# Scheduling changes on the Scalar, Vector and Tensor engines: weight splits spread over the attention jobs, residual sums signalled per token tile, and square-root table preparation before the later norms

A Trainium2 kernel in raw Bass, reviewed for correctness before it was run.

## The reference

~~~python
import jax, jax.numpy as jnp
from jax import lax
import numpy as np
D_MODEL = 1024
BATCH = 1
SEQ = 256
DEPTH = 2
ROPE_THETA = 10000.0
Q_BLOCK = 128
NORM_EPS = 1e-6
SUBLN_EPS = 1e-5
DA_HEAD_DIM = 64
DA_V_DIM = 2 * DA_HEAD_DIM
DA_WIDTH = D_MODEL // 2
DA_HEADS = DA_WIDTH // DA_V_DIM
MLA_V_DIM = 128
MLA_WIDTH = D_MODEL - DA_WIDTH
MLA_HEADS = MLA_WIDTH // MLA_V_DIM
MLA_Q_RANK = D_MODEL // 4
MLA_KV_RANK = D_MODEL // 8
MLA_NOPE_DIM = 64
MLA_ROPE_DIM = 32
MLA_QK_DIM = MLA_NOPE_DIM + MLA_ROPE_DIM
MIX_WIDTH = DA_WIDTH + MLA_WIDTH
IN_SIZES = (
    DA_HEADS * 2 * DA_HEAD_DIM,
    DA_HEADS * 2 * DA_HEAD_DIM,
    DA_HEADS * DA_V_DIM,
    MLA_Q_RANK,
    MLA_KV_RANK,
    MLA_ROPE_DIM,
)
IN_COLS = sum(IN_SIZES)
IN_SPLITS = [int(v) for v in np.cumsum(IN_SIZES)[:-1]]
FF_DENSE = 2816
N_EXPERTS = 8
TOP_K = 2
FF_EXPERT = (7 * D_MODEL) // 2
N_DENSE = (DEPTH + 1) // 2
N_MOE = DEPTH // 2
kernel_name = "hybrid_diffattn_mla_moe_encoder"
def rmsnorm(x, g, eps=NORM_EPS):
    xf = x.astype(jnp.float32)
    y = xf * lax.rsqrt(jnp.mean(xf * xf, axis=-1, keepdims=True) + eps)
    return (y * g.astype(jnp.float32)).astype(x.dtype)
def rope_tables(positions, dim):
    inv = 1.0 / (ROPE_THETA ** (jnp.arange(0, dim, 2, dtype=jnp.float32) / dim))
    ang = positions.astype(jnp.float32)[..., None] * inv
    return jnp.cos(ang), jnp.sin(ang)
def apply_rope(x, cos, sin):
    extra = x.ndim - 3
    shp = cos.shape[:2] + (1,) * extra + cos.shape[-1:]
    c, s = cos.reshape(shp), sin.reshape(shp)
    xf = x.astype(jnp.float32)
    half = x.shape[-1] // 2
    x1, x2 = xf[..., :half], xf[..., half:]
    return jnp.concatenate([x1 * c - x2 * s, x1 * s + x2 * c], axis=-1).astype(x.dtype)
def map_query_blocks(fn, q):
    b, s = q.shape[:2]
    nb = s // Q_BLOCK
    qb = jnp.moveaxis(q.reshape((b, nb, Q_BLOCK) + q.shape[2:]), 1, 0)
    out = lax.map(fn, qb)
    out = jnp.moveaxis(out, 0, 1)
    return out.reshape((b, s) + out.shape[3:])
def diff_attention(q, k, v, lam):
    scale = DA_HEAD_DIM ** -0.5
    kf = k.astype(jnp.float32)
    vf = v.astype(jnp.float32)
    def block(qb):
        s = jnp.einsum('bqhcd,bkhcd->bhcqk', qb.astype(jnp.float32), kf) * scale
        p = jax.nn.softmax(s, axis=-1)
        w = p[:, :, 0] - lam * p[:, :, 1]
        return jnp.einsum('bhqk,bkhd->bqhd', w, vf)
    return map_query_blocks(block, q)
def softmax_attention(q, k, v, scale):
    kf = k.astype(jnp.float32)
    vf = v.astype(jnp.float32)
    def block(qb):
        s = jnp.einsum('bqhd,bkhd->bhqk', qb.astype(jnp.float32), kf) * scale
        p = jax.nn.softmax(s, axis=-1)
        return jnp.einsum('bhqk,bkhd->bqhd', p, vf)
    return map_query_blocks(block, q)
def swiglu(h, w_gate, w_up, w_down):
    return (jax.nn.silu(h @ w_gate) * (h @ w_up)) @ w_down
def moe_swiglu(h, router, w_gate, w_up, w_down):
    b, s, d = h.shape
    t = h.reshape(b * s, d)
    logits = (t @ router).astype(jnp.float32)
    top_v, top_i = lax.top_k(logits, TOP_K)
    gates = jax.nn.softmax(top_v, axis=-1)
    combine = jnp.sum(jax.nn.one_hot(top_i, N_EXPERTS, dtype=jnp.float32)
                      * gates[..., None], axis=1)
    y = jnp.zeros((b * s, d), jnp.float32)
    for e in range(N_EXPERTS):
        ye = swiglu(t, w_gate[e], w_up[e], w_down[e]).astype(jnp.float32)
        y = y + combine[:, e:e + 1] * ye
    return y.reshape(b, s, d).astype(h.dtype)
def setup_inputs(seed: int = 0) -> dict:
    key = jax.random.key(seed)
    ks = jax.random.split(key, 24)
    f32 = jnp.float32
    def nrm(k, shape, fan_in):
        return jax.random.normal(k, shape, f32) * (fan_in ** -0.5)
    def gain(k, shape):
        return 1.0 + 0.01 * jax.random.normal(k, shape, f32)
    return {
        "x": jax.random.normal(ks[0], (BATCH, SEQ, D_MODEL), f32),
        "positions": jnp.tile(jnp.arange(SEQ, dtype=jnp.int32)[None, :], (BATCH, 1)),
        "w_in": nrm(ks[1], (DEPTH, D_MODEL, IN_COLS), D_MODEL),
        "w_out": nrm(ks[2], (DEPTH, MIX_WIDTH, D_MODEL), MIX_WIDTH),
        "norm_mix": gain(ks[3], (DEPTH, D_MODEL)),
        "norm_ffn": gain(ks[4], (DEPTH, D_MODEL)),
        "da_lambda_q1": 0.1 * jax.random.normal(ks[5], (DEPTH, DA_HEAD_DIM), f32),
        "da_lambda_k1": 0.1 * jax.random.normal(ks[6], (DEPTH, DA_HEAD_DIM), f32),
        "da_lambda_q2": 0.1 * jax.random.normal(ks[7], (DEPTH, DA_HEAD_DIM), f32),
        "da_lambda_k2": 0.1 * jax.random.normal(ks[8], (DEPTH, DA_HEAD_DIM), f32),
        "da_subln": gain(ks[9], (DEPTH, DA_V_DIM)),
        "mla_q_norm": gain(ks[10], (DEPTH, MLA_Q_RANK)),
        "mla_w_uq": nrm(ks[11], (DEPTH, MLA_Q_RANK, MLA_HEADS * MLA_QK_DIM), MLA_Q_RANK),
        "mla_kv_norm": gain(ks[12], (DEPTH, MLA_KV_RANK)),
        "mla_w_ukv": nrm(ks[13], (DEPTH, MLA_KV_RANK, MLA_HEADS * (MLA_NOPE_DIM + MLA_V_DIM)), MLA_KV_RANK),
        "ffn_w_gate": nrm(ks[14], (N_DENSE, D_MODEL, FF_DENSE), D_MODEL),
        "ffn_w_up": nrm(ks[15], (N_DENSE, D_MODEL, FF_DENSE), D_MODEL),
        "ffn_w_down": nrm(ks[16], (N_DENSE, FF_DENSE, D_MODEL), FF_DENSE),
        "moe_router": nrm(ks[17], (N_MOE, D_MODEL, N_EXPERTS), D_MODEL),
        "moe_w_gate": nrm(ks[18], (N_MOE, N_EXPERTS, D_MODEL, FF_EXPERT), D_MODEL),
        "moe_w_up": nrm(ks[19], (N_MOE, N_EXPERTS, D_MODEL, FF_EXPERT), D_MODEL),
        "moe_w_down": nrm(ks[20], (N_MOE, N_EXPERTS, FF_EXPERT, D_MODEL), FF_EXPERT),
        "norm_final": gain(ks[21], (D_MODEL,)),
    }
def reference(x, positions, w_in, w_out, norm_mix, norm_ffn,
              da_lambda_q1, da_lambda_k1, da_lambda_q2, da_lambda_k2, da_subln,
              mla_q_norm, mla_w_uq, mla_kv_norm, mla_w_ukv,
              ffn_w_gate, ffn_w_up, ffn_w_down,
              moe_router, moe_w_gate, moe_w_up, moe_w_down, norm_final):
    b, s, _ = x.shape
    cos_da, sin_da = rope_tables(positions, DA_HEAD_DIM)
    cos_ml, sin_ml = rope_tables(positions, MLA_ROPE_DIM)
    for l in range(DEPTH):
        h = rmsnorm(x, norm_mix[l])
        proj = h @ w_in[l]
        da_q, da_k, da_v, c_q, c_kv, k_rope = jnp.split(proj, IN_SPLITS, axis=-1)
        da_q = apply_rope(da_q.reshape(b, s, DA_HEADS, 2, DA_HEAD_DIM), cos_da, sin_da)
        da_k = apply_rope(da_k.reshape(b, s, DA_HEADS, 2, DA_HEAD_DIM), cos_da, sin_da)
        da_v = da_v.reshape(b, s, DA_HEADS, DA_V_DIM)
        lambda_init = 0.8 - 0.6 * float(np.exp(-0.3 * l))
        lam = (jnp.exp(jnp.sum(da_lambda_q1[l].astype(jnp.float32) * da_lambda_k1[l].astype(jnp.float32)))
               - jnp.exp(jnp.sum(da_lambda_q2[l].astype(jnp.float32) * da_lambda_k2[l].astype(jnp.float32)))
               + lambda_init)
        o_da = diff_attention(da_q, da_k, da_v, lam)
        o_da = rmsnorm(o_da, da_subln[l], SUBLN_EPS) * (1.0 - lambda_init)
        o_da = o_da.reshape(b, s, DA_WIDTH).astype(x.dtype)
        q = (rmsnorm(c_q, mla_q_norm[l]) @ mla_w_uq[l]).reshape(b, s, MLA_HEADS, MLA_QK_DIM)
        q = jnp.concatenate([q[..., :MLA_NOPE_DIM],
                             apply_rope(q[..., MLA_NOPE_DIM:], cos_ml, sin_ml)], axis=-1)
        kv = (rmsnorm(c_kv, mla_kv_norm[l]) @ mla_w_ukv[l]).reshape(
            b, s, MLA_HEADS, MLA_NOPE_DIM + MLA_V_DIM)
        k_nope, v_ml = kv[..., :MLA_NOPE_DIM], kv[..., MLA_NOPE_DIM:]
        k_pe = apply_rope(k_rope[:, :, None, :], cos_ml, sin_ml)
        k = jnp.concatenate([k_nope, jnp.broadcast_to(k_pe, (b, s, MLA_HEADS, MLA_ROPE_DIM))], axis=-1)
        o_ml = softmax_attention(q, k, v_ml, MLA_QK_DIM ** -0.5)
        o_ml = o_ml.reshape(b, s, MLA_WIDTH).astype(x.dtype)
        x = x + jnp.concatenate([o_da, o_ml], axis=-1) @ w_out[l]
        h = rmsnorm(x, norm_ffn[l])
        if l % 2 == 0:
            i = l // 2
            x = x + swiglu(h, ffn_w_gate[i], ffn_w_up[i], ffn_w_down[i])
        else:
            i = l // 2
            x = x + moe_swiglu(h, moe_router[i], moe_w_gate[i], moe_w_up[i], moe_w_down[i])
    return rmsnorm(x, norm_final)
_drawn_inputs = setup_inputs
def setup_inputs(seed=0):
    import zlib
    import numpy as np
    out = dict(_drawn_inputs(seed))
    spreads = {}
    factors = {'norm_ffn': 6.272,
     'da_subln': 4.694,
     'mla_q_norm': 8.0,
     'mla_kv_norm': 8.0,
     'norm_final': 5.486}
    for name, (base, spread) in spreads.items():
        noise = np.random.default_rng([zlib.crc32(name.encode()), seed]).standard_normal(out[name].shape)
        drawn = base * np.exp(spread * noise) if base else spread * noise
        out[name] = __import__('jax').numpy.asarray(drawn.astype(out[name].dtype))
    for name, factor in factors.items():
        out[name] = (out[name] * factor).astype(out[name].dtype)
    return out
~~~

## The kernel before

This version passed the check below.

Parts that the change does not touch are left out, as marked.

~~~python
from contextlib import ExitStack
import numpy as np
import concourse.bass as bass
from concourse import mybir
P = 128
D = 1024
S = 256
TOKS = S // P
KC = D // P
DEPTH = 2
NORM_EPS, SUBLN_EPS = 1e-6, 1e-5
DA_HEADS, DA_DIM, DA_V = 4, 64, 128
DA_COLS = DA_HEADS * 2 * DA_DIM
HALF = DA_DIM // 2
ML_HEADS, NOPE, ROPE, ML_V = 4, 64, 32, 128
ML_QK = NOPE + ROPE
Q_RANK, KV_RANK = 256, 128
ML_Q_COLS = ML_HEADS * ML_QK
KV_HEAD = NOPE + ML_V
KV_COLS = ML_HEADS * KV_HEAD
REST = Q_RANK + KV_RANK + ROPE
IN_COLS = 3 * DA_COLS + REST
FREQS = HALF + ROPE // 2
FF_DENSE, FF_EXPERT = 2816, 3584
EXPERTS = 8
FB = 512
DENSE_STEPS = -(-FF_DENSE // FB)
DENSE_LAST = FF_DENSE - (DENSE_STEPS - 1) * FB
STEPS = FF_EXPERT // FB
UNIT = 1024
TILE_UNITS = 4
SLOTS = 3
MOE_SLOTS = 6
RING = 6
AHEAD = 5
LAYER_UNITS = (4 + 2) * TILE_UNITS
DENSE_UNITS = 2 * TILE_UNITS * DENSE_STEPS + TILE_UNITS * (DENSE_STEPS - 1) + DENSE_LAST // P
DENSE_TILES = 3 * DENSE_STEPS
STEP_UNITS, STEP_TILES = 3 * TILE_UNITS, 3
EXPERT_UNITS, EXPERT_TILES = STEPS * STEP_UNITS, STEPS * STEP_TILES
LAYER_TILES = 6
UNIT0 = (0, LAYER_UNITS + DENSE_UNITS)
TILE0 = (0, LAYER_TILES + DENSE_TILES)
MOE_UNIT, MOE_TILE = UNIT0[1] + LAYER_UNITS, TILE0[1] + LAYER_TILES
DENSE_UNIT, DENSE_TILE = LAYER_UNITS, LAYER_TILES
SHORT_TILE = DENSE_TILE + DENSE_TILES - 1
SHORT_BY = TILE_UNITS - DENSE_LAST // P
PAIR = 2
PAIR_STEPS = (STEPS - 3) // PAIR
assert STEP_UNITS % RING == 0 and STEP_TILES % SLOTS == 0 and PAIR * STEP_TILES % MOE_SLOTS == 0
assert EXPERTS % PAIR == 0 and PAIR * EXPERT_TILES % MOE_SLOTS == 0 and (STEPS - 3) % PAIR == 0
JOBS = 12
DA_JOBS = DA_HEADS * TOKS
TWO_PI = 2 * np.pi
_C1 = float(np.float32(np.round(TWO_PI * 2**7) / 2**7))
_C2 = float(np.float32(np.round((TWO_PI - _C1) * 2**19) / 2**19))
_C3 = float(np.float32(TWO_PI - _C1 - _C2))
PI_DOWN = 3.1415925
NORM_PARTS, HEAD_PARTS = 4, 2
LAYER_PARTS = 2 * NORM_PARTS + HEAD_PARTS
IN_TILES = ((3 * DA_COLS, REST), (0, DA_COLS), (DA_COLS, DA_COLS), (2 * DA_COLS, DA_COLS))
def parts_before(norm):
    return norm // 2 * LAYER_PARTS + norm % 2 * (NORM_PARTS + HEAD_PARTS)
# ... lines 64 to 68 left out
class Place:
# ... lines 70 to 78 left out
    def _dyn(self, n, per_expert, per_step):
# ... lines 80 to 82 left out
        return n
    def used(self, i):
        return self._dyn(self.unit + i + 1, EXPERT_UNITS, STEP_UNITS)
    def ring(self, i):
# ... lines 87 to 110 left out
def encoder(nc, x_in, positions, w_in, w_out, norm_mix, norm_ffn, lq1, lk1, lq2, lk2, da_subln, mla_q_norm, mla_w_uq,
# ... lines 112 to 114 left out
    ALU, ACT, AX = mybir.AluOpType, mybir.ActivationFunctionType, mybir.AxisListType
    with ExitStack() as ctx:
        def sb(name, shape, dt=F32):
            return ctx.enter_context(nc.sbuf_tensor(name, shape, dt))
        def sem(name):
            return ctx.enter_context(nc.semaphore(name))
        TILE = TILE_UNITS * UNIT
# ... lines 122 to 137 left out
        ARENA = 15232
# ... lines 139 to 170 left out
        MOE_AT = 2 * TILE
# ... lines 172 to 174 left out
        MOE_END = MOE_AT + 2 * FB
# ... lines 176 to 231 left out
        psum = ctx.enter_context(nc.psum_tensor("psum", [P, 8, 512], F32))
# ... lines 233 to 250 left out
        lat_sd_ready, lat_ready = sem("lat_sd_ready"), sem("lat_ready")
        lat_turned, cqT_ready, ckT_ready = sem("lat_turned"), sem("cqT_ready"), sem("ckT_ready")
        ml_proj = sem("ml_proj")
        ml_nope, ml_qk = sem("ml_nope"), sem("ml_qk")
        ml_turned, ml_qT, ml_kT = sem("ml_turned"), sem("ml_qT"), sem("ml_kT")
        scored, max_ready, probs_ready, mix_ready = sem("scored"), sem("max_ready"), sem("probs_ready"), sem("mix_ready")
        probs_turned, probsT_ready, pv_ready, o_ready = (sem("probs_turned"), sem("probsT_ready"), sem("pv_ready"),
                                                         sem("o_ready"))
        o_sd_ready = sem("o_sd_ready")
        x_added = sem("x_added")
        angles, sines_ready = sem("angles"), sem("sines_ready")
        dots, lam_exp = sem("dots"), sem("lam_exp")
        vstep, astep = sem("vstep"), sem("astep")
        silu_ready, act_ready = sem("silu_ready"), sem("act_ready")
        act_turned, aT_hi_ready, aT_lo_ready = sem("act_turned"), sem("aT_hi_ready"), sem("aT_lo_ready")
        r_split, routed_ps, router_exp, router_d = sem("r_split"), sem("routed_ps"), sem("router_exp"), sem("router_d")
        mask_ready, ranked_ps, flag_ready, h_hi_ready, h_split = (sem("mask_ready"), sem("ranked_ps"), sem("flag_ready"),
                                                                  sem("h_hi_ready"), sem("h_split"))
        pick_ready, gathered, g_ready = sem("pick_ready"), sem("gathered"), sem("g_ready")
# ... lines 270 to 272 left out
        GATHER_BANKS = (3, 4, 7, 1)
        SCATTER_BANKS = (3, 4, 7, 6)
# ... lines 275 to 290 left out
        def _(sp):
# ... lines 292 to 313 left out
            def load_start():
                sp.dma_start(pos_i[:, :], positions.rearrange("o (t p) -> p (o t)", p=P),
                             allow_slow_non_contiguous=True).then_inc(rope_in, 16)
                sp.dma_start(freq[:, :], freqs.to_broadcast([P, FREQS])).then_inc(rope_in, 16)
                for i, vec in enumerate((lq1, lk1, lq2, lk2)):
# ... lines 319 to 396 left out
        def _(pool):
            pool.memset(ident[:, :], 0.0).then_inc(iotas, 1)
            pool.memset(before[:, :], 1.0).then_inc(iotas, 1)
            pool.memset(ones[:, :], 1.0).then_inc(consts, 1)
            pool.memset(eps_t[:, 0:1], NORM_EPS).then_inc(consts, 1)
            pool.memset(eps_t[:, 1:2], SUBLN_EPS).then_inc(consts, 1)
            pool.wait_ge(iotas, 2)
            pool.affine_select(out=ident[:, :], in_=ident[:, :], compare_op=ALU.not_equal, fill=1.0, base=0,
# ... lines 405 to 407 left out
            pool.iota(slot_no[:, :], pattern=[[1, P]], base=0, channel_multiplier=0,
                      allow_small_or_imprecise_dtypes=True).then_inc(consts, 1)
            pool.iota(expert_no[:, :, :], pattern=[[0, TOKS], [1, EXPERTS]], base=-EXPERTS, channel_multiplier=0,
                      allow_small_or_imprecise_dtypes=True).then_inc(consts, 1)
        CONSTS = 7
        @block.scalar
        def _(sc):
# ... lines 415 to 419 left out
            def high(place, units, cols=FB):
                for i in units:
                    if i % TILE_UNITS == 0:
                        sc.wait_ge(loaded[place.slot(i // TILE_UNITS)], place.loaded(i // TILE_UNITS))
                    if place.unit + i >= RING:
                        sc.wait_ge(unit_used, place.used(i - RING))
                    src = raw[place.slot(i // TILE_UNITS)][:, i % TILE_UNITS * UNIT:(i % TILE_UNITS + 1) * UNIT]
                    dst = w_hi[place.ring(i)][:, :]
                    if cols < FB:
                        src = src.rearrange("p (c n) -> p c n", c=2)[:, :, 0:cols]
                        dst = dst.rearrange("p (c n) -> p c n", c=2)[:, :, 0:cols]
                    sc.activation(dst, src, ACT.Copy).then_inc(hi_ready, 1)
            def norm(k):
                if k:
                    sc.wait_ge(x_added, {1: 2, 2: 3, 3: 5, 4: 6}[k])
                else:
                    sc.wait_ge(x_loaded[0], 16)
                chain(sc.activation(h[:, 0, :], x[:, 0, :], ACT.Square, scale=D ** -0.5, accum_out=mean_sq[:, 0:1]))
                if k == 0:
                    sc.wait_ge(consts, CONSTS)
                sc.wait_ge(sq_ready, k + 1)
                sc.activation(norm_sd[:, :], mean_sq[:, :], ACT.Sqrt, bias=eps_t[:, 0:1]).then_inc(sd_ready, 1)
            def turn(k, first_bank):
                for g in range(4):
                    sc.wait_ge(turned, 4 * k + g + 1)
                    t, c = g % 2, 4 * (g // 2)
                    sc.activation(hT_hi[:, c:c + 4, t * P:(t + 1) * P],
                                  bank[first_bank + g].rearrange("p (c t) -> p c t", c=4), ACT.Copy).then_inc(tT_hi, 1)
            def heads_of(b, heads=ML_HEADS):
                return b[:, 0:ML_Q_COLS].rearrange("p (h c) -> p h c", c=ML_QK)
            def attention(l):
                place = Place(UNIT0[l], TILE0[l])
                high(place, range(AHEAD, 7))
                sc.wait_ge(unit_used, place.used(3))
                for t in range(TOKS):
                    ins = sc.activation(rest[:, t, :], bank[t][:, 0:REST], ACT.Copy)
                ins.then_inc(v_copied, 1)
                sc.wait_ge(v_copied, 2 * l + 1)
                for t in range(TOKS):
                    for i, (a, n) in enumerate(((0, Q_RANK), (Q_RANK, KV_RANK))):
                        ins = sc.activation(junk[:, 0:n], rest[:, t, a:a + n], ACT.Square, scale=n ** -0.5,
                                            accum_out=lat_sq[:, t, i:i + 1])
                        chain(ins)
                sc.activation(lat_sd[:, :, :], lat_sq[:, :, :], ACT.Sqrt, bias=eps_t[:, 0:1]).then_inc(lat_sd_ready, 1)
                high(place, range(7, 10))
                sc.wait_ge(lat_turned, 2 * l + 1)
# ... lines 466 to 471 left out
                high(place, range(14, 18))
                sc.wait_ge(unit_used, place.used(15))
                for t in range(TOKS):
                    ins = sc.activation(v_da[:, t, :], bank[6 + t], ACT.Copy)
# ... lines 476 to 483 left out
                    sc.wait_ge(da_turned, 4 * l + g + 1)
                    sc.activation(qT_da[:, 2 * g:2 * g + 2, :], bank[g].rearrange("p (h t) -> p h t", h=2),
                                  ACT.Copy, scale=DA_DIM ** -0.5).then_inc(da_qT, 1)
                for g in range(2):
                    sc.wait_ge(ml_turned, 4 * l + g + 1)
                    sc.activation(qT_ml[0:ML_QK, 2 * g:2 * g + 2, :], bank[2 + g][0:ML_QK, :].rearrange("p (h t) -> p h t", h=2),
                                  ACT.Copy, scale=ML_QK ** -0.5).then_inc(ml_qT, 1)
                base = JOBS * l
                for i in range(JOBS + 3):
                    if i == 3:
                        high(place, range(18, 16 + AHEAD))
                    j = i
                    if j < JOBS:
                        sc.wait_ge(max_ready, base + j + 1)
                        if j >= 2:
                            sc.wait_ge(probs_turned, base + j - 1)
                        for c in range(2):
                            ins = sc.activation(probs[j % 2][:, c, :], scores[j % 2][:, c, :], ACT.Exp,
                                                bias=neg_max[:, j, c:c + 1], accum_out=row_sum[:, j, c:c + 1])
                        ins.then_inc(probs_ready, 1)
# ... lines 504 to 511 left out
                    if 0 <= j < DA_JOBS:
                        sc.wait_ge(o_ready, base + j + 1)
                        t, hd = j % 2, j // 2
                        ins = sc.activation(o_squares[:, j, :], h[:, t, hd * P:(hd + 1) * P], ACT.Square, scale=DA_V ** -0.5,
                                            accum_out=o_sq[:, t, hd:hd + 1])
                        if j == DA_JOBS - 1:
                            chain(ins)
                            sc.activation(o_sd[:, :, :], o_sq[:, :, :], ACT.Sqrt, bias=eps_t[:, 1:2]).then_inc(o_sd_ready, 1)
                turn(3 * l + 1, 0)
                high(place, range(16 + AHEAD, 24))
                nxt = (Place, ExpertPlace)[l](UNIT0[l] + LAYER_UNITS, TILE0[l] + LAYER_TILES)
                high(nxt, range(AHEAD))
                norm(2 * l + 1)
                turn(3 * l + 2, 0)
            def silu_of(step, fb_count, toks, cols):
                sc.wait_ge(unit_used, step.used(3))
                if not (isinstance(fb_count, int) and fb_count == 1):
                    sc.wait_ge(act_ready, fb_count - 1)
                for t in range(toks):
                    ins = sc.activation(silu[toks][:, t, 0:cols], bank[t][:, 0:cols], ACT.Silu)
                ins.then_inc(silu_ready, 1)
            def act_hi(count, toks, banks, chunks):
                for t in range(toks):
                    sc.wait_ge(act_turned, count + t + 1)
# ... lines 536 to 552 left out
            with sc.Fori(0, DENSE_STEPS - 2) as i:
# ... lines 554 to 557 left out
                silu_of(step, i + 2, TOKS, FB)
                high(step, range(9, 12))
            last = Place(DENSE_UNIT + 8 + STEP_UNITS * (DENSE_STEPS - 2), DENSE_TILE + 2 + STEP_TILES * (DENSE_STEPS - 2))
            high(last, range(0, AHEAD), DENSE_LAST)
            act_hi((DENSE_STEPS - 2) * TOKS, TOKS, (2, 3), FB // P)
            high(last, range(AHEAD, 8), DENSE_LAST)
            high(last, [8])
            silu_of(last, DENSE_STEPS, TOKS, DENSE_LAST)
            high(last, range(9, 12 + DENSE_LAST // P))
            act_hi((DENSE_STEPS - 1) * TOKS, TOKS, (2, 3), DENSE_LAST // P)
            high(Place(UNIT0[1], TILE0[1]), range(4), REST)
            high(Place(UNIT0[1], TILE0[1]), [4])
            norm(2)
            turn(3, 4)
            attention(1)
            sc.wait_ge(routed_ps, 1)
            for t in range(TOKS):
                sc.activation(h_hi[:, t, :], h[:, t, :], ACT.Copy).then_inc(h_hi_ready, 1)
            sc.wait_ge(router_d, 1)
            sc.activation(rs["e"][:, :], rs["d"][:, :], ACT.Exp).then_inc(router_exp, 1)
            def experts(unit0, tile0, fb0, tok0, e0):
                def gather_out(e):
                    for g in range(4):
                        sc.wait_ge(gathered, (e + e0) * 4 + g + 1)
                        dst = (g_hi, g_lo)[g // 2]
                        sc.activation(dst[:, g % 2 * 4:g % 2 * 4 + 4, :], bank[GATHER_BANKS[g]].rearrange("p (c t) -> p c t", c=4),
                                      ACT.Copy).then_inc(g_ready, 1)
                def y_out(nxt):
                    sc.wait_ge(unit_used, nxt.used(-1))
                    for half in range(2):
                        sc.activation(y_hi[:, half * 512:(half + 1) * 512], bank[5 + half], ACT.Copy,
# ... lines 589 to 592 left out
                def steps(e, place):
# ... lines 594 to 600 left out
                    high(step, range(3))
                    sc.wait_ge(pick_turned, e + (e0 + 1))
                    sc.activation(slot_gate[:, :], bank[5][:, S:S + 1], ACT.Copy)
                    sc.activation(pickT[:, :, :], bank[5][:, 0:S].rearrange("p (t s) -> p t s", t=TOKS),
# ... lines 605 to 622 left out
                    step0(e + 1, nxt, range(3, 8))
                def pair(p, place, more):
                    for n in range(PAIR):
                        here, nxt = place.plus(n * EXPERT_UNITS, n * EXPERT_TILES), place.plus((n + 1) * EXPERT_UNITS, (n + 1) * EXPERT_TILES)
                        steps(p * PAIR + n, here)
                        if more or n < PAIR - 1:
                            change(p * PAIR + n, nxt)
                        else:
                            high(nxt, [-1])
                            y_out(nxt)
                first = ExpertPlace(unit0, tile0)
                if e0:
                    high(first, range(AHEAD))
                gather_out(0)
                step0(0, first, range(AHEAD, 8))
                with sc.Fori(0, EXPERTS // PAIR - 1) as p:
                    pair(p, ExpertPlace(unit0, tile0, e=p), True)
                p = EXPERTS // PAIR - 1
                pair(p, first.plus(p * PAIR * EXPERT_UNITS, p * PAIR * EXPERT_TILES), False)
            experts(MOE_UNIT, MOE_TILE, DENSE_STEPS, DENSE_STEPS * TOKS, 0)
            sc.wait_ge(flag_ready, 1)
            some_over = sc.value_load(over_i[0:1, 0:1], min_val=0, max_val=1)
            with sc.If(some_over == 1):
                experts(MOE_UNIT + EXPERTS * EXPERT_UNITS, MOE_TILE + EXPERTS * EXPERT_TILES,
                        DENSE_STEPS + EXPERTS * STEPS, DENSE_STEPS * TOKS + EXPERTS * STEPS, EXPERTS)
            norm(4)
        @block.vector
        def _(ve):
            steps_done = [0]
            def chain(ins):
                steps_done[0] += 1
                ins.then_inc(vstep, 1)
                ve.wait_ge(vstep, steps_done[0])
            def low(place, units, cols=FB):
                for i in units:
                    ve.wait_ge(hi_ready, place.used(i))
                    src = raw[place.slot(i // TILE_UNITS)][:, i % TILE_UNITS * UNIT:(i % TILE_UNITS + 1) * UNIT]
                    hi, lo = w_hi[place.ring(i)][:, :].bitcast(F32), w_lo[place.ring(i)][:, :]
                    if cols < FB:
                        src, hi, lo = (a.rearrange("p (c n) -> p c n", c=2)[:, :, 0:cols] for a in (src, hi, lo))
                    ve.tensor_tensor(lo, src, hi, ALU.subtract).then_inc(lo_ready, 1)
            def norm(k):
                if k == 0:
                    ve.wait_ge(x_loaded[1], 16)
                elif k < 4:
                    ve.wait_ge(x_added, {1: 2, 2: 3, 3: 5}[k])
                ve.tensor_tensor_reduce(h[:, 1, :], x[:, 1, :], x[:, 1, :], 1.0 / D, 0.0, ALU.mult, ALU.add,
                                        mean_sq[:, 1:2]).then_inc(sq_ready, 1)
                ve.wait_ge(sd_ready, k + 1)
                chain(ve.reciprocal(norm_r[:, :], norm_sd[:, :]))
                ve.wait_ge(gain_loaded[k % 2], 16 * (k // 2 + 1))
                if k == 0:
                    ve.wait_ge(x_loaded[0], 16)
                for g in range(4):
                    t, half = (g % 2, g // 2) if k < 4 else (g // 2, g % 2)
# ... lines 678 to 687 left out
            def rotate(dst, src, t, heads, half, at):
# ... lines 689 to 697 left out
                return ve.tensor_tensor(dst, a, b, ALU.add)
            def rotate_da(l, n, dst, banks):
                ve.wait_ge(unit_used, Place(UNIT0[l], TILE0[l]).used(4 * n + 7))
                for t in range(TOKS):
                    ins = rotate(dst[:, t, :].rearrange("p (h c) -> p h c", c=DA_DIM),
# ... lines 703 to 707 left out
            def attention(l):
# ... lines 709 to 749 left out
                    ve.wait_ge(da_turned, 4 * l + 3 + g)
                    ve.tensor_copy(kT_da[:, 2 * g:2 * g + 2, :],
                                   bank[6 + g].rearrange("p (h t) -> p h t", h=2)).then_inc(da_kT, 1)
                for g in range(2):
                    ve.wait_ge(ml_turned, 4 * l + 3 + g)
                    ve.tensor_copy(kT_ml[0:ML_QK, 2 * g:2 * g + 2, :],
                                   bank[4 + g][0:ML_QK, :].rearrange("p (h t) -> p h t", h=2)).then_inc(ml_kT, 1)
                base = JOBS * l
                for i in range(JOBS + 4):
                    if i == 3:
                        low(place, range(18, 16 + AHEAD))
                    j = i
                    if j < JOBS:
                        ve.wait_ge(scored, base + j + 1)
                        ve.tensor_reduce(neg_max[:, j, :], scores[j % 2], AX.X, ALU.max, negate=True).then_inc(max_ready, 1)
                    j = i - 1
                    if 0 <= j < JOBS:
                        ve.wait_ge(probs_ready, base + j + 1)
                        ins = ve.reciprocal(row_inv[:, j, :], row_sum[:, j, :])
                        if j < DA_JOBS:
# ... lines 770 to 789 left out
                    if 0 <= j < JOBS:
                        ve.wait_ge(pv_ready, base + j + 1)
                        if j < DA_JOBS:
                            t, hd = j % 2, j // 2
                            ins = ve.tensor_scalar(h[:, t, hd * P:(hd + 1) * P], bank[6 + j % 2][:, 0:P],
                                                   row_inv[:, j, 0:1], None, ALU.mult)
                        else:
                            t, pair = j % 2, (j - DA_JOBS) // 2
                            for c in range(2):
                                col = DA_HEADS * DA_V + (2 * pair + c) * P
                                ins = ve.tensor_scalar(h[:, t, col:col + P], bank[6 + j % 2][:, c * P:(c + 1) * P],
                                                       row_inv[:, j, c:c + 1], None, ALU.mult)
                        ins.then_inc(o_ready, 1)
                turn(3 * l + 1, 0)
                low(place, range(16 + AHEAD, 24))
                nxt = (Place, ExpertPlace)[l](UNIT0[l] + LAYER_UNITS, TILE0[l] + LAYER_TILES)
                low(nxt, [0])
                for n in range(2):
                    ve.wait_ge(unit_used, place.used(19 + 4 * n))
                    for t in range(TOKS):
                        xs = x[:, t, n * 512:(n + 1) * 512]
                        ins = ve.tensor_tensor(xs, xs, bank[4 + 2 * n + t], ALU.add)
                    ins.then_inc(x_added, 1)
                    if n == 0:
                        low(nxt, range(1, AHEAD))
                norm(2 * l + 1)
                turn(3 * l + 2, 0)
            def multiply(up_used, fb_count, toks, up_banks, cols):
                ve.wait_ge(silu_ready, fb_count)
                ve.wait_ge(unit_used, up_used)
                for t in range(toks):
                    ins = ve.tensor_tensor(act[toks][:, t, 0:cols], silu[toks][:, t, 0:cols], bank[up_banks[t]][:, 0:cols], ALU.mult)
                ins.then_inc(act_ready, 1)
            def act_lo(count, toks, banks, chunks):
                for t in range(toks):
                    ve.wait_ge(aT_hi_ready, count + t + 1)
# ... lines 826 to 876 left out
            low(last, range(0, AHEAD), DENSE_LAST)
            act_lo((DENSE_STEPS - 2) * TOKS, TOKS, (2, 3), FB // P)
            low(last, range(AHEAD, 8), DENSE_LAST)
            low(last, range(8, 12))
            multiply(last.used(7), DENSE_STEPS, TOKS, (2, 3), DENSE_LAST)
            low(last, range(12, 12 + DENSE_LAST // P))
            act_lo((DENSE_STEPS - 1) * TOKS, TOKS, (2, 3), DENSE_LAST // P)
            low(Place(UNIT0[1], TILE0[1]), range(4), REST)
            low(Place(UNIT0[1], TILE0[1]), [4])
            ve.wait_ge(unit_used, Place(UNIT0[1], TILE0[1]).used(-1))
            for t in range(TOKS):
                for half in range(2):
                    xs = x[:, t, half * 512:(half + 1) * 512]
                    ins = ve.tensor_tensor(xs, xs, bank[4 + 2 * t + half][:, :], ALU.add)
            ins.then_inc(x_added, 1)
            norm(2)
            turn(3, 4)
            attention(1)
            ve.wait_ge(routed_ps, 1)
            shape = [P, TOKS, EXPERTS]
            def wide(a):
                return a[:, :].unsqueeze(2).to_broadcast(shape)
            chain(ve.tensor_copy(logit_halves[:, :, :, :],
                                 bank[5][:, 0:TOKS * 2 * EXPERTS].rearrange("p (t i e) -> p t i e", t=TOKS, i=2)))
# ... lines 901 to 912 left out
            ve.tensor_tensor(rs["d"][:, :], rs["m2"][:, :], rs["m1"][:, :], ALU.subtract).then_inc(router_d, 1)
            ve.tensor_tensor(mask[:, :, 0:EXPERTS], rt["first"][:, :, :], rt["second"][:, :, :], ALU.add).then_inc(mask_ready, 1)
            for t in range(TOKS):
                ve.wait_ge(h_hi_ready, t + 1)
# ... lines 917 to 932 left out
            def experts(unit0, tile0, fb0, tok0, e0, ranks):
# ... lines 934 to 940 left out
                def y_out(e):
                    for half in range(2):
                        part = slice(half * 512, (half + 1) * 512)
                        ve.wait_ge(y_hi_ready, (e + e0) * 2 + half + 1)
                        ve.scalar_tensor_tensor(out=y_lo[:, part], in0=bank[5 + half], scalar=slot_gate[:, 0:1],
                                                in1=y_hi[:, part].bitcast(F32), op0=ALU.mult, op1=ALU.subtract).then_inc(y_lo_ready, 1)
                def add_out(e):
                    for g in range(4):
                        ve.wait_ge(scattered, (e + e0) * 4 + g + 1)
                        t, half = g % 2, g // 2
                        xs = x[:, t, half * 512:(half + 1) * 512]
                        ve.tensor_tensor(xs, xs, bank[SCATTER_BANKS[g]], ALU.add).then_inc(scatter_added, 1)
                def block0(e, place):
                    low(place.plus(8, 2), range(3))
                    multiply(place.used(7), e * STEPS + (fb0 + 1), 1, (1,), FB)
                def steps(e, place, more):
# ... lines 957 to 966 left out
                    if more:
                        ve.wait_ge(pick_turned, e + (e0 + 1))
                        choose(e + 1)
                    step_of(step.plus(STEP_UNITS, STEP_TILES), 2)
# ... lines 971 to 994 left out
                else:
                    gates()
                low(first, range(AHEAD, 8))
                block0(0, first)
                with ve.Fori(0, EXPERTS // PAIR - 1) as p:
                    pair(p, ExpertPlace(unit0, tile0, e=p), True)
                p = EXPERTS // PAIR - 1
                pair(p, first.plus(p * PAIR * EXPERT_UNITS, p * PAIR * EXPERT_TILES), False)
                add_out(EXPERTS - 1)
                ve.wait_ge(scatter_added, (e0 + EXPERTS) * 4 + 4)
            ve.sem_inc(scatter_added, 4)
            experts(MOE_UNIT, MOE_TILE, DENSE_STEPS, DENSE_STEPS * TOKS, 0, rank[0])
            ve.wait_ge(flag_ready, 1)
            some_over = ve.value_load(over_i[0:1, 0:1], min_val=0, max_val=1)
            with ve.If(some_over == 1):
                experts(MOE_UNIT + EXPERTS * EXPERT_UNITS, MOE_TILE + EXPERTS * EXPERT_TILES,
                        DENSE_STEPS + EXPERTS * STEPS, DENSE_STEPS * TOKS + EXPERTS * STEPS, EXPERTS, rank[1])
            ve.sem_inc(x_added, 1)
            norm(4)
        @block.tensor
        def _(pe):
            def product(out_ap, a_hi, a_lo, b_hi, b_lo, first, last):
                pe.matmul(out_ap, a_hi, b_hi, start=first, stop=False)
                pe.matmul(out_ap, a_hi, b_lo, start=False, stop=False)
                return pe.matmul(out_ap, a_lo, b_hi, start=False, stop=last)
            def columns(place, i0, a_hi, a_lo, toks, banks, cols, turned_now=None):
                for u in range(TILE_UNITS):
                    if turned_now is not None and u % 2 == 0:
                        pe.wait_ge(tT_lo, 4 * turned_now + u + 2)
                    pe.wait_ge(lo_ready, place.used(i0 + u))
                    r = place.ring(i0 + u)
                    for c in range(2):
                        k = 2 * u + c
                        for t in range(toks):
                            tk = slice(t * P, (t + 1) * P)
                            w = slice(c * 512, c * 512 + cols)
                            ins = product(bank[banks[t]][:, 0:cols], a_hi[:, k, tk], a_lo[:, k, tk],
                                          w_hi[r][:, w], w_lo[r][:, w], k == 0, k == KC - 1)
                    ins.then_inc(unit_used, 1)
            def down(place, i0, toks, banks, chunks, first, last):
                for c in range(chunks):
                    pe.wait_ge(lo_ready, place.used(i0 + c))
                    r = place.ring(i0 + c)
                    for t in range(toks):
                        tk = slice(t * P, (t + 1) * P)
                        for half in range(2):
                            w = slice(half * 512, (half + 1) * 512)
                            ins = product(bank[banks[2 * t + half]][:, :], aT_hi[:, c, tk], aT_lo[:, c, tk],
                                          w_hi[r][:, w], w_lo[r][:, w], first and c == 0, last and c == chunks - 1)
                    ins.then_inc(unit_used, 1)
            def turn(k, first_bank, waits):
                for g in range(4):
                    pe.wait_ge(*waits[g])
                    t, c0 = g % 2, 4 * (g // 2)
                    for c in range(4):
                        ins = pe.transpose(bank[first_bank + g][:, c * P:(c + 1) * P], h[:, t, (c0 + c) * P:(c0 + c + 1) * P],
                                           ident[:, :])
                    ins.then_inc(turned, 1)
            def turn_norm(k, norm, first_bank):
                turn(k, first_bank, [(h_ready, parts_before(norm) + g + 1) for g in range(4)])
            def attention(l):
# ... lines 1056 to 1153 left out
                turn_norm(3 * l + 2, 2 * l + 1, 0)
            def turn_act(count, toks, banks, chunks):
                pe.wait_ge(act_ready, count)
                for t in range(toks):
# ... lines 1158 to 1163 left out
            Y = (4, 5, 6, 7)
            def dense_step(place, count, cols, first, turned_now=None):
                if not (isinstance(count, int) and count == 1):
                    pe.wait_ge(silu_ready, count - 1)
# ... lines 1168 to 1172 left out
                    down(place, 8, TOKS, Y, FB // P, first, False)
                turn_act(count, TOKS, (2, 3), cols // P)
            dense_step(Place(DENSE_UNIT, DENSE_TILE), 1, FB, None, 2)
            dense_step(Place(DENSE_UNIT + 8, DENSE_TILE + 2), 2, FB, True)
            with pe.Fori(0, DENSE_STEPS - 3) as i:
                dense_step(Place(DENSE_UNIT + 8 + STEP_UNITS, DENSE_TILE + 2 + STEP_TILES, fb=i), i + 3, FB, False)
            last = Place(DENSE_UNIT + 8 + STEP_UNITS * (DENSE_STEPS - 2), DENSE_TILE + 2 + STEP_TILES * (DENSE_STEPS - 2))
            dense_step(last, DENSE_STEPS, DENSE_LAST, False)
            pe.wait_ge(aT_lo_ready, DENSE_STEPS * TOKS)
            down(last, 12, TOKS, Y, DENSE_LAST // P, False, True)
            attention(1)
            pe.wait_ge(r_split, 2)
            logits = bank[5][:, 0:TOKS * 2 * EXPERTS].rearrange("p (t n) -> p t n", t=TOKS)
            for k in range(KC):
                for t in range(TOKS):
                    if k % 4 == 0:
                        pe.wait_ge(tT_lo, 4 * 5 + k // 2 + t + 1)
                    tk = slice(t * P, (t + 1) * P)
                    pe.matmul(logits[:, t, :], hT_hi[:, k, tk], r_halves[:, k, :, :].rearrange("p i e -> p (i e)"),
# ... lines 1192 to 1196 left out
            E = EXPERTS
# ... lines 1198 to 1201 left out
            pe.matmul(bank[6][:, 2 * E:3 * E], ones[:, :], m[0], start=True, stop=False)
            pe.matmul(bank[6][:, 2 * E:3 * E], ones[:, :], m[1], start=False, stop=True).then_inc(ranked_ps, 1)
            def experts(unit0, tile0, fb0, tok0, e0):
                def gather(e):
                    pe.wait_ge(pick_ready, e + (e0 + 1))
                    for g in range(4):
                        src = (h_hi, h_lo)[g // 2]
                        if isinstance(e, int) and e0 == 0 and g % 2 == 0:
                            pe.wait_ge(*((h_hi_ready, TOKS) if g == 0 else (h_split, TOKS)))
                        for c in range(4):
                            k = 4 * (g % 2) + c
# ... lines 1213 to 1216 left out
                def gate(e, place):
                    pe.wait_ge(g_ready, (e + e0) * 4 + 4)
                    columns(place, 0, g_hi, g_lo, 1, (0,), FB)
                def turn_pick(e):
# ... lines 1221 to 1228 left out
                def steps(e, reg):
# ... lines 1230 to 1236 left out
                    pe.wait_ge(aT_lo_ready, e * STEPS + (tok0 + 1))
                    pe.wait_ge(pickT_ready, e + (e0 + 1))
                    pe.wait_ge(scatter_added, (e + e0) * 4 + 4)
                    down(step, 8, 1, (5, 6), FB // P, True, False)
                    turn_act(e * STEPS + (fb0 + 2), 1, (2,), FB // P)
# ... lines 1242 to 1253 left out
                def scatter(e):
                    for g in range(4):
                        t, half = g % 2, g // 2
                        pe.wait_ge(y_lo_ready, (e + e0) * 2 + half + 1)
                        part = slice(half * 512, (half + 1) * 512)
                        pe.matmul(bank[SCATTER_BANKS[g]], pickT[:, t, :], y_hi[:, part], start=True, stop=False)
                        pe.matmul(bank[SCATTER_BANKS[g]], pickT[:, t, :], y_lo[:, part], start=False, stop=True).then_inc(scattered, 1)
                first = Place(unit0, tile0)
                gather(0)
# ... lines 1263 to 1283 left out
_INS = ["x", "positions", "w_in", "w_out", "norm_mix", "norm_ffn", "da_lambda_q1", "da_lambda_k1", "da_lambda_q2",
        "da_lambda_k2", "da_subln", "mla_q_norm", "mla_w_uq", "mla_kv_norm", "mla_w_ukv", "ffn_w_gate", "ffn_w_up",
        "ffn_w_down", "moe_router", "moe_w_gate", "moe_w_up", "moe_w_down", "norm_final"]
def kernel(**inputs):
# ... lines 1288 to 1291 left out
    for name in _INS + ["rope_freqs"]:
        a = rope_freqs() if name == "rope_freqs" else np.ascontiguousarray(inputs[name])
        arrays[f"in_{name}"] = a
        args.append(nc.dram_tensor(f"in_{name}", a.shape, mybir.dt.from_np(a.dtype), kind="ExternalInput").ap())
    out = nc.dram_tensor("out_x", (1, S, D), mybir.dt.float32, kind="ExternalOutput").ap()
# ... lines 1297 to 1300 left out
~~~

## The change

The change shortens the waits around the attention loop and the norms. The weight units 18 to 21 are split one at a time between attention jobs. The residual sum of token tile 0 is signalled before that of tile 1, after the dense layer and after the experts, so the Scalar engine can begin its half of the norm earlier. A one-column `Sqrt` activation, `root_table()`, brings in the square-root table while the Scalar engine would otherwise be waiting.

~~~diff
--- before.py
+++ after.py
@@ -50,8 +50,10 @@
 assert STEP_UNITS % RING == 0 and STEP_TILES % SLOTS == 0 and PAIR * STEP_TILES % MOE_SLOTS == 0
 assert EXPERTS % PAIR == 0 and PAIR * EXPERT_TILES % MOE_SLOTS == 0 and (STEPS - 3) % PAIR == 0
 JOBS = 12
 DA_JOBS = DA_HEADS * TOKS
+JOB_UNITS = {3: 18, 5: 19, 7: 20, 9: 21}
+JOB_AHEAD = 22
 TWO_PI = 2 * np.pi
 _C1 = float(np.float32(np.round(TWO_PI * 2**7) / 2**7))
 _C2 = float(np.float32(np.round((TWO_PI - _C1) * 2**19) / 2**19))
 _C3 = float(np.float32(TWO_PI - _C1 - _C2))
@@ -256,8 +258,9 @@
         scored, max_ready, probs_ready, mix_ready = sem("scored"), sem("max_ready"), sem("probs_ready"), sem("mix_ready")
         probs_turned, probsT_ready, pv_ready, o_ready = (sem("probs_turned"), sem("probsT_ready"), sem("pv_ready"),
                                                          sem("o_ready"))
         o_sd_ready = sem("o_sd_ready")
+        dense_summed = sem("dense_summed")
         x_added = sem("x_added")
         angles, sines_ready = sem("angles"), sem("sines_ready")
         dots, lam_exp = sem("dots"), sem("lam_exp")
         vstep, astep = sem("vstep"), sem("astep")
@@ -430,16 +433,18 @@
                         dst = dst.rearrange("p (c n) -> p c n", c=2)[:, :, 0:cols]
                     sc.activation(dst, src, ACT.Copy).then_inc(hi_ready, 1)
             def norm(k):
                 if k:
-                    sc.wait_ge(x_added, {1: 2, 2: 3, 3: 5, 4: 6}[k])
+                    sc.wait_ge(x_added, {1: 2, 2: 3, 3: 6, 4: 7}[k])
                 else:
                     sc.wait_ge(x_loaded[0], 16)
                 chain(sc.activation(h[:, 0, :], x[:, 0, :], ACT.Square, scale=D ** -0.5, accum_out=mean_sq[:, 0:1]))
                 if k == 0:
                     sc.wait_ge(consts, CONSTS)
                 sc.wait_ge(sq_ready, k + 1)
                 sc.activation(norm_sd[:, :], mean_sq[:, :], ACT.Sqrt, bias=eps_t[:, 0:1]).then_inc(sd_ready, 1)
+            def root_table():
+                chain(sc.activation(junk[:, 0:1], eps_t[:, 0:1], ACT.Sqrt))
             def turn(k, first_bank):
                 for g in range(4):
                     sc.wait_ge(turned, 4 * k + g + 1)
                     t, c = g % 2, 4 * (g // 2)
@@ -489,10 +494,10 @@
                     sc.activation(qT_ml[0:ML_QK, 2 * g:2 * g + 2, :], bank[2 + g][0:ML_QK, :].rearrange("p (h t) -> p h t", h=2),
                                   ACT.Copy, scale=ML_QK ** -0.5).then_inc(ml_qT, 1)
                 base = JOBS * l
                 for i in range(JOBS + 3):
-                    if i == 3:
-                        high(place, range(18, 16 + AHEAD))
+                    if i in JOB_UNITS:
+                        high(place, [JOB_UNITS[i]])
                     j = i
                     if j < JOBS:
                         sc.wait_ge(max_ready, base + j + 1)
                         if j >= 2:
@@ -517,9 +522,9 @@
                         if j == DA_JOBS - 1:
                             chain(ins)
                             sc.activation(o_sd[:, :, :], o_sq[:, :, :], ACT.Sqrt, bias=eps_t[:, 1:2]).then_inc(o_sd_ready, 1)
                 turn(3 * l + 1, 0)
-                high(place, range(16 + AHEAD, 24))
+                high(place, range(JOB_AHEAD, 24))
                 nxt = (Place, ExpertPlace)[l](UNIT0[l] + LAYER_UNITS, TILE0[l] + LAYER_TILES)
                 high(nxt, range(AHEAD))
                 norm(2 * l + 1)
                 turn(3 * l + 2, 0)
@@ -563,8 +568,9 @@
             high(last, range(AHEAD, 8), DENSE_LAST)
             high(last, [8])
             silu_of(last, DENSE_STEPS, TOKS, DENSE_LAST)
             high(last, range(9, 12 + DENSE_LAST // P))
+            root_table()
             act_hi((DENSE_STEPS - 1) * TOKS, TOKS, (2, 3), DENSE_LAST // P)
             high(Place(UNIT0[1], TILE0[1]), range(4), REST)
             high(Place(UNIT0[1], TILE0[1]), [4])
             norm(2)
@@ -628,8 +634,9 @@
                         if more or n < PAIR - 1:
                             change(p * PAIR + n, nxt)
                         else:
                             high(nxt, [-1])
+                            root_table()
                             y_out(nxt)
                 first = ExpertPlace(unit0, tile0)
                 if e0:
                     high(first, range(AHEAD))
@@ -644,8 +651,9 @@
             some_over = sc.value_load(over_i[0:1, 0:1], min_val=0, max_val=1)
             with sc.If(some_over == 1):
                 experts(MOE_UNIT + EXPERTS * EXPERT_UNITS, MOE_TILE + EXPERTS * EXPERT_TILES,
                         DENSE_STEPS + EXPERTS * STEPS, DENSE_STEPS * TOKS + EXPERTS * STEPS, EXPERTS)
+                sc.wait_ge(x_added, 8)
             norm(4)
         @block.vector
         def _(ve):
             steps_done = [0]
@@ -664,9 +672,9 @@
             def norm(k):
                 if k == 0:
                     ve.wait_ge(x_loaded[1], 16)
                 elif k < 4:
-                    ve.wait_ge(x_added, {1: 2, 2: 3, 3: 5}[k])
+                    ve.wait_ge(x_added, {1: 2, 2: 4, 3: 6}[k])
                 ve.tensor_tensor_reduce(h[:, 1, :], x[:, 1, :], x[:, 1, :], 1.0 / D, 0.0, ALU.mult, ALU.add,
                                         mean_sq[:, 1:2]).then_inc(sq_ready, 1)
                 ve.wait_ge(sd_ready, k + 1)
                 chain(ve.reciprocal(norm_r[:, :], norm_sd[:, :]))
@@ -755,10 +763,10 @@
                     ve.tensor_copy(kT_ml[0:ML_QK, 2 * g:2 * g + 2, :],
                                    bank[4 + g][0:ML_QK, :].rearrange("p (h t) -> p h t", h=2)).then_inc(ml_kT, 1)
                 base = JOBS * l
                 for i in range(JOBS + 4):
-                    if i == 3:
-                        low(place, range(18, 16 + AHEAD))
+                    if i in JOB_UNITS:
+                        low(place, [JOB_UNITS[i]])
                     j = i
                     if j < JOBS:
                         ve.wait_ge(scored, base + j + 1)
                         ve.tensor_reduce(neg_max[:, j, :], scores[j % 2], AX.X, ALU.max, negate=True).then_inc(max_ready, 1)
@@ -800,9 +808,9 @@
                                 ins = ve.tensor_scalar(h[:, t, col:col + P], bank[6 + j % 2][:, c * P:(c + 1) * P],
                                                        row_inv[:, j, c:c + 1], None, ALU.mult)
                         ins.then_inc(o_ready, 1)
                 turn(3 * l + 1, 0)
-                low(place, range(16 + AHEAD, 24))
+                low(place, range(JOB_AHEAD, 24))
                 nxt = (Place, ExpertPlace)[l](UNIT0[l] + LAYER_UNITS, TILE0[l] + LAYER_TILES)
                 low(nxt, [0])
                 for n in range(2):
                     ve.wait_ge(unit_used, place.used(19 + 4 * n))
@@ -882,14 +890,17 @@
             low(last, range(12, 12 + DENSE_LAST // P))
             act_lo((DENSE_STEPS - 1) * TOKS, TOKS, (2, 3), DENSE_LAST // P)
             low(Place(UNIT0[1], TILE0[1]), range(4), REST)
             low(Place(UNIT0[1], TILE0[1]), [4])
-            ve.wait_ge(unit_used, Place(UNIT0[1], TILE0[1]).used(-1))
             for t in range(TOKS):
+                if t < TOKS - 1:
+                    ve.wait_ge(dense_summed, t + 1)
+                else:
+                    ve.wait_ge(unit_used, Place(UNIT0[1], TILE0[1]).used(-1))
                 for half in range(2):
                     xs = x[:, t, half * 512:(half + 1) * 512]
                     ins = ve.tensor_tensor(xs, xs, bank[4 + 2 * t + half][:, :], ALU.add)
-            ins.then_inc(x_added, 1)
+                ins.then_inc(x_added, 1)
             norm(2)
             turn(3, 4)
             attention(1)
             ve.wait_ge(routed_ps, 1)
@@ -1000,17 +1011,18 @@
                     pair(p, ExpertPlace(unit0, tile0, e=p), True)
                 p = EXPERTS // PAIR - 1
                 pair(p, first.plus(p * PAIR * EXPERT_UNITS, p * PAIR * EXPERT_TILES), False)
                 add_out(EXPERTS - 1)
+                ve.wait_ge(scatter_added, (e0 + EXPERTS) * 4 + 3)
+                ve.sem_inc(x_added, 1)
                 ve.wait_ge(scatter_added, (e0 + EXPERTS) * 4 + 4)
             ve.sem_inc(scatter_added, 4)
             experts(MOE_UNIT, MOE_TILE, DENSE_STEPS, DENSE_STEPS * TOKS, 0, rank[0])
             ve.wait_ge(flag_ready, 1)
             some_over = ve.value_load(over_i[0:1, 0:1], min_val=0, max_val=1)
             with ve.If(some_over == 1):
                 experts(MOE_UNIT + EXPERTS * EXPERT_UNITS, MOE_TILE + EXPERTS * EXPERT_TILES,
                         DENSE_STEPS + EXPERTS * STEPS, DENSE_STEPS * TOKS + EXPERTS * STEPS, EXPERTS, rank[1])
-            ve.sem_inc(x_added, 1)
             norm(4)
         @block.tensor
         def _(pe):
             def product(out_ap, a_hi, a_lo, b_hi, b_lo, first, last):
@@ -1030,9 +1042,9 @@
                             w = slice(c * 512, c * 512 + cols)
                             ins = product(bank[banks[t]][:, 0:cols], a_hi[:, k, tk], a_lo[:, k, tk],
                                           w_hi[r][:, w], w_lo[r][:, w], k == 0, k == KC - 1)
                     ins.then_inc(unit_used, 1)
-            def down(place, i0, toks, banks, chunks, first, last):
+            def down(place, i0, toks, banks, chunks, first, last, summed=None):
                 for c in range(chunks):
                     pe.wait_ge(lo_ready, place.used(i0 + c))
                     r = place.ring(i0 + c)
                     for t in range(toks):
@@ -1040,8 +1052,10 @@
                         for half in range(2):
                             w = slice(half * 512, (half + 1) * 512)
                             ins = product(bank[banks[2 * t + half]][:, :], aT_hi[:, c, tk], aT_lo[:, c, tk],
                                           w_hi[r][:, w], w_lo[r][:, w], first and c == 0, last and c == chunks - 1)
+                        if summed is not None and c == chunks - 1 and t < toks - 1:
+                            ins.then_inc(summed, 1)
                     ins.then_inc(unit_used, 1)
             def turn(k, first_bank, waits):
                 for g in range(4):
                     pe.wait_ge(*waits[g])
@@ -1178,9 +1192,9 @@
                 dense_step(Place(DENSE_UNIT + 8 + STEP_UNITS, DENSE_TILE + 2 + STEP_TILES, fb=i), i + 3, FB, False)
             last = Place(DENSE_UNIT + 8 + STEP_UNITS * (DENSE_STEPS - 2), DENSE_TILE + 2 + STEP_TILES * (DENSE_STEPS - 2))
             dense_step(last, DENSE_STEPS, DENSE_LAST, False)
             pe.wait_ge(aT_lo_ready, DENSE_STEPS * TOKS)
-            down(last, 12, TOKS, Y, DENSE_LAST // P, False, True)
+            down(last, 12, TOKS, Y, DENSE_LAST // P, False, True, dense_summed)
             attention(1)
             pe.wait_ge(r_split, 2)
             logits = bank[5][:, 0:TOKS * 2 * EXPERTS].rearrange("p (t n) -> p t n", t=TOKS)
             for k in range(KC):
~~~

## The check

The check is the build for the chip, then a run in the instruction-level simulator with its race detector on. The run must end, and the outputs must be finite and agree with the reference within bounds. The ways it can end:

A. it passes
B. a data race: two accesses to the same memory (SBUF, PSUM or DRAM) that nothing orders, a PSUM bank conflict among them
C. a semaphore race: a wait that different increments can meet, or an increment or clear that is not ordered with a wait and can change what the wait sees
D. deadlock or hang: instructions wait on each other for ever, whether the build finds the cycle, the simulator stops, or the run times out
E. NaN or inf turns up in an output or on the way
F. wrong values: finite, but they differ from the reference by more than the check allows
G. a read of memory that was never written or still holds another tile's data, or an access out of bounds
H. the build refuses the kernel: no space, an operand or instruction that the hardware rules do not allow, or a check of the builder such as low-precision accumulation
I. the chip stops the program with an error

## The review, before the run

**Least trusted place: `root_table()` inside `experts`.** It is `chain(sc.activation(junk[:, 0:1], eps_t[:, 0:1], ACT.Sqrt))`. The Scalar engine's `chain` is in the omitted lines 415–419. The Vector engine's copy is five lines long, and so is that gap. It adds one to a Python counter, attaches an increment of the step semaphore, and waits for the counter's value. The Scalar copy must do the same on `astep`, so its wait values are fixed when the kernel is built.

`experts` is traced twice on the Scalar engine: once unconditionally and once under `with sc.If(some_over == 1)`. In each trace `pair(..., False)` reaches the `else` branch exactly once and calls `root_table()`. The looped `pair(..., True)` never does, so `Fori` adds no problem.

Counting the visible `chain` calls on this engine:
- Norms 0 to 3 give 4.
- Each attention gives 4 latent squares plus 1 before `o_sd`, so 10 for two layers.
- The dense `root_table()` makes 15, and the first `experts` makes 16.
- The `root_table()` inside the `If` makes 17 at build time.
- The Square in `norm(4)` therefore waits for `astep >= 18`.

If the branch is not taken, `astep` is 16 before `norm(4)` and 17 after its Square. Hidden `chain` calls outside the branch, and outside any `Fori` body, would shift both sides equally. No later instruction can supply the missing increment. The Scalar engine would stop before the final `Sqrt`, `sd_ready` would never reach 5, and the Vector engine would wait at `ve.wait_ge(sd_ready, k + 1)`.

**Is the branch taken?** It handles an expert with more than 128 tokens. There are 256 tokens with two choices each over 8 experts, so the mean is 64 per expert. Independent choices give a spread of about 7. Tokens are somewhat correlated through attention, but 128 is very far off, so the branch should be skipped. Of the other semaphores advanced inside it, `norm(4)` waits only on `x_added`, for 7, which the unconditional pass reaches; others, such as `hi_ready` and `scatter_added`, are not waited on by `norm(4)`. The earlier version survived a skipped branch because its `norm(4)` waited on no semaphore advanced inside it: `x_added` was then raised after the branch.

**`x_added`.**
- Attention 0 brings it to 2, and the dense sums to 3 and 4.
- Attention 1 brings it to 6, the experts to 7, and the optional pass to 8.
- Scalar `norm(2)` waits for 3 and reads only `x[:, 0, :]`; Vector `norm(2)` waits for 4.
- Both engines wait for 6 at `norm(3)`.
- Scalar `norm(4)` waits for 7, with 8 inside the branch. These agree.

**Last expert sum.** `scatter_added` starts at 4, so the last expert ends at 36. The wait for 35 covers g = 0, 1, 2. With `t, half = g % 2, g // 2`, both halves of tile 0 are finished by then. The remaining g = 3 writes tile 1, which Scalar does not read. Vector then waits for 36.

**`dense_summed`.** `DENSE_LAST` is 256, so there are two chunks. The increment is on the last matmul of t = 0 in c = 1. Vector then reads banks 4 and 5 while the Tensor engine writes 6 and 7. The t = 1 sum keeps the `unit_used` wait. No instruction carries both increments.

**Weight ring.** Units 18 to 21 reuse units 12 to 15, consumed before the jobs start. `range(JOB_AHEAD, 24)` covers 22 and 23, with no unit skipped or repeated. Both engines use the same order.

**Job loop coupling.** Vector at i = 5, 7, 9 now waits for Scalar to reach the same i. This is safe if Scalar's `o_ready` lag is no shorter than Vector's output lag. Those lag lines are omitted, so a small doubt remains, and it too would be a hang.

**`junk`.** Its allocation is omitted. If it overlays an arena region used by the dense or expert phase, the one-column write would race there. The same doubt covers `h[:, 0, :]`, which is written slightly earlier in `norm(4)`.

**Numerics and tables.** The Trainium skill's "ScalarE: Activation LUTs" says loads are per table set, so a dummy `Sqrt` is a sensible way to move the switch. It reads initialised `eps_t` and its result is unused. No model arithmetic changes.

Chances: A 6%, B 8%, C 3%, D 80%, E 0.5%, F 1%, G 0.5%, H 0.5%, I 0.5%.

Forecast: D.

## The result

The version deadlocked.

~~~text
DeadlockException: Deadlock detected!
simulate(): machine quiescent with 6 timeline(s) still parked — deadlock:
  core 0 I-1069: parked on SemWait { wait: SyncWait { sync_type: semaphore, id: 122, ant_name: Some("h_ready"), wait_mode: sem_ge_imm, wait_value: Some(22), wait_reg: None }, receive_overhead_ns: 0 }
  core 0 I-11419: parked on SemWait { wait: SyncWait { sync_type: semaphore, id: 97, ant_name: Some("barrier_Pool_Activation_PE_DVE_SP_release"), wait_mode: sem_ge_imm, wait_value: Some(1), wait_reg: None }, receive_overhead_ns: 12 }
  core 0 I-11425: parked on SemWait { wait: SyncWait { sync_type: semaphore, id: 96, ant_name: Some("barrier_Pool_Activation_PE_DVE_SP_gather"), wait_mode: sem_ge_imm, wait_value: Some(4), wait_reg: None }, receive_overhead_ns: 8 }
  core 0 I-4407: parked on SemWait { wait: SyncWait { sync_type: semaphore, id: 158, ant_name: Some("astep"), wait_mode: sem_ge_imm, wait_value: Some(18), wait_reg: None }, receive_overhead_ns: 4 }
  core 0 I-7815: parked on SemWait { wait: SyncWait { sync_type: semaphore, id: 121, ant_name: Some("sd_ready"), wait_mode: sem_ge_imm, wait_value: Some(5), wait_reg: None }, receive_overhead_ns: 7 }
  core 0 I-7817: parked on DeviceAcquire { device: Engine { engine: DVE, component: WAIT_STAGE }, role: OTHER, parts: DeviceParts { mask: 65535, mode: 0 } }
  The program has branches, so an instruction said to be still to come may never run.
  Core 0: ACT is stuck at I-4407 (EventSemaphore, just before kernel.py:444): astep (Sem158) is 17 and must be >= 18. ACT I-4396 (Activation, kernel.py:446) would have added 1, but ACT has gone past it and it hasn't run.
  Core 0: PL is stuck at I-11425 (EventSemaphore, just after kernel.py:413): barrier_Pool_Activation_PE_DVE_SP_gather (Sem96) is 1 and must be >= 4. SP I-11422 (Drain, just after kernel.py:397) would add 1, but comes 3 instructions after I-1069, where SP is stuck; 2 more instructions would add to it.
  Core 0: PE is stuck at I-11419 (EventSemaphore, just after kernel.py:1274): barrier_Pool_Activation_PE_DVE_SP_release (Sem97) is 0 and must be >= 1. PL I-11426 (EventSemaphore) would add 4, but comes 1 instruction after I-11425, where PL is stuck.
  Core 0: SP is stuck at I-1069 (DMACopy, kernel.py:397): h_ready (Sem122) is 20 and must be >= 22. DVE I-7818 (TensorScalarPtr, kernel.py:687) would add 1, but comes 2 instructions after I-7815, where DVE is stuck; 3 more instructions would add to it.
[cut]
~~~

## The repair

A later version passed the same check. Against the failing version:

~~~diff
--- before.py
+++ after.py
@@ -629,19 +629,20 @@
                     step0(e + 1, nxt, range(3, 8))
                 def pair(p, place, more):
                     for n in range(PAIR):
                         here, nxt = place.plus(n * EXPERT_UNITS, n * EXPERT_TILES), place.plus((n + 1) * EXPERT_UNITS, (n + 1) * EXPERT_TILES)
                         steps(p * PAIR + n, here)
                         if more or n < PAIR - 1:
                             change(p * PAIR + n, nxt)
                         else:
                             high(nxt, [-1])
-                            root_table()
+                            if e0 == 0:
+                                root_table()
                             y_out(nxt)
                 first = ExpertPlace(unit0, tile0)
                 if e0:
                     high(first, range(AHEAD))
                 gather_out(0)
                 step0(0, first, range(AHEAD, 8))
                 with sc.Fori(0, EXPERTS // PAIR - 1) as p:
                     pair(p, ExpertPlace(unit0, tile0, e=p), True)
                 p = EXPERTS // PAIR - 1
~~~

## Why

**The fault.** The new helper is `chain(sc.activation(junk[:, 0:1], eps_t[:, 0:1], ACT.Sqrt))`. It is called in the `else` branch of `pair`, inside `experts`. The Scalar engine traces `experts` twice: once unconditionally, and once under `with sc.If(some_over == 1)`.

The Scalar `chain` itself is in lines left out. The message fits the Vector form: a counter kept while the program is built, an increment on the instruction, and a wait for a fixed value. The parked wait is `sem_ge_imm` on `astep`, value 18. Each trace of the helper therefore raises every later wait value, but the semaphore rises only if the instruction runs.

**The count.** The visible `chain` calls on this engine, grouped rather than in code order:
- Norms 0 to 3 make 4, and two attentions of five make 10, so 14.
- The `root_table()` in the dense tail makes 15.
- The unconditional `experts` makes 16.
- The `experts` under the `If` makes 17 when built.
- The Square in `norm(4)` makes 18 when built.

With the branch skipped, `astep` stands at 16 before `norm(4)`, and the Square brings it to 17. The tool reports exactly that: "astep (Sem158) is 17 and must be >= 18". It also names the missing increment: "ACT I-4396 (Activation, kernel.py:446) would have added 1, but ACT has gone past it and it hasn't run." Counted from the diff's hunk header, line 446 is the body of `root_table` and line 444 is the `Sqrt` of `norm`.

**The chain of waits.** On the Scalar engine, I-4396 comes first and was jumped over. The wait I-4407 comes later, and nothing after it can supply the missing count. Behind that wait is the `Sqrt` in `norm(4)`, which would raise `sd_ready` to 5.
- Vector waits in its own `norm(4)` at I-7815 for `sd_ready` >= 5. The addition to `h_ready` that the tool names, I-7818, comes after that point.
- SP at I-1069 waits for `h_ready` >= 22. The value is 20, which equals `parts_before(4)`, so none of the last norm's parts has been made.
- PE has reached the closing barrier and waits for its release. PL must first collect four arrivals and has one; SP's arrival, for instance, lies behind its stuck DMA.

There is no cycle at the root. A wait counts an instruction that did not run, and the other engines queue behind it.

**The repair.** `if e0 == 0:` guards the call. `e0` is a Python argument, 0 in the unconditional pass and `EXPERTS` in the conditional one. The call is therefore no longer traced inside the `If`, and on the visible count `norm(4)` waits for 17, which its Square supplies on either path. This cures the fault: the count no longer depends on a runtime branch.

The early table load is kept for the unconditional pass. In the conditional pass the helper is absent, and `norm(4)` still has its own `Sqrt`.

**What has nothing to do with it.** The repair leaves everything else as it was, and that version passed. The split of units 18 to 21 over the jobs, `dense_summed`, the new `x_added` values, the dense-tail `root_table()` and `sc.wait_ge(x_added, 8)` did not cause the hang.

**Not settled.** The overflow branch was skipped in the failing run. On the taken path the failing version would have reached 18 at this wait; that is not run. Nothing shown says that the repaired version was tested with the branch taken, so the wait for `x_added` of 8 has no run shown behind it.

## On a chip

Yes. With the branch skipped, the Scalar engine would wait for a semaphore value that no instruction supplies, and the run would hang until the timeout. This rests on the code and on the Trainium skill's "Debugging Trainium Hangs", which lists unsatisfiable semaphore waits as a cause of kernel hangs; no chip run is shown.

## The review in hindsight

The review was right in the letter and in the mechanism. The deciding step was to count `chain` calls as built against those that run: "If the branch is not taken, `astep` is 16 before `norm(4)` and 17 after its Square", against a wait for 18. The tool printed both numbers.

Two further steps were needed. One was to infer from the Vector engine's copy that the hidden Scalar `chain` keeps its counter at build time. The other was to decide that the branch is skipped, from a mean of 64 tokens per expert against the limit of 128. The tool's remark that ACT went past I-4396 without running it bears out the second. The predicted follow-on wait for `sd_ready` of 5 on the Vector engine also appeared.

The doubts left open, about the job loop's coupling and about `junk`, caused no failure: the repaired version kept both and passed.

## What to carry to other kernels

When a helper hides a build-time counter behind a semaphore wait, check every call added to code traced under a runtime `If`: the counter advances at the trace, the semaphore only if the branch runs. Count increments against the first later wait on both paths, and keep the number the same on each. When one function is traced both inside and outside a branch, a Python argument that differs between the traces can keep such a call out of the branch.
